# Two-layer conditioned decoder trunk with mixed attention and gated convolutional MLP

A Trainium2 kernel in raw Bass, and a series of changes to it. Each change is traced through the code, then its result is given.

The kernel runs a two-layer decoder on 256 tokens of width 2048, with each engine's instruction stream written by hand and ordered against the others by semaphores. The GpSimd queue loads the modulation matrix `w_mod` in chunks of eight pieces, into the four slots of `mraw` and, for some early chunks, into borrowed buffers. For each chunk ScalarE writes the products of piece 0 into `macc` and counts them on `mod_first`; VectorE adds pieces 1 to 7, fourteen products counted on `mod_acc`, and TensorE reduces the sum. Projection weights come through `raw` on the sync queue and are used there or split into `w_hi` and `w_lo` for three-product matmuls. Landing semaphores order data before use, and the consumers' counters order each reuse of a slot.

## The inputs

The reference program's inputs, by name, type and shape:

~~~text
x: float32 [1, 256, 2048]
c: float32 [1, 2048]
w_mod: float32 [2, 2048, 12288]
b_mod: float32 [2, 12288]
norm_gain: float32 [2, 2, 2048]
w_attn_in: float32 [1, 2048, 6152]
b_forget: float32 [1, 8]
w_attn_out: float32 [1, 2048, 2048]
w_pool: float32 [1, 4, 512, 512]
pool_scale: float32 [1, 2048]
w_up: float32 [2, 2048, 11264]
conv_w: float32 [2, 3, 11264]
conv_b: float32 [2, 11264]
w_down: float32 [2, 5632, 2048]
final_gain: float32 [2048]
~~~

## The kernel

This version passes the check below. Parts that the changes do not touch are left out, as marked.

~~~python
from contextlib import ExitStack
import concourse.bass as bass
from concourse import mybir
ALU = mybir.AluOpType
ACT = mybir.ActivationFunctionType
F32 = mybir.dt.float32
F32R = mybir.dt.float32r
AX_X = mybir.AxisListType.X
P = 128
NEG = -1.0e30
EPS = 1e-6
ds = bass.ds
def decoder_trunk(nc, x, c, w_mod, b_mod, norm_gain, w_attn_in, b_forget, w_attn_out, w_pool,
                  pool_scale, w_up, conv_w, conv_b, w_down, final_gain, out):
    _, SEQ, D = x.shape
    LAYERS = w_mod.shape[0]
    F2 = w_up.shape[2]
    FF = F2 // 2
    NF = b_forget.shape[1]
    HD = 128
    QT = SEQ // P
    KT = D // P
    FT = FF // P
    FT2 = 2 * FT
    assert SEQ == 256 and D == 2048 and LAYERS == 2 and NF == 8 and FT == 44
    SCALE = float(HD) ** -0.5
    NH = D // HD
    NSB = NH - NF
    UNIT_K, UNIT_N = 4, 512
    Q_QKV, Q_OUT, Q_UP, Q_DOWN = 12, 4, 2 * FT // 4, FT // 4
    QUAD_OUT = Q_QKV
    QUAD_FFN = [Q_QKV + Q_OUT, Q_QKV + Q_OUT + Q_UP + Q_DOWN + 1]
    QUAD_POOL = QUAD_FFN[1] - 1
    QUADS = QUAD_FFN[1] + Q_UP + Q_DOWN
    UNITS = 4 * QUADS
    START = 24
    H0 = START
    BLOCKS = [(0, 4), (4, 4), (8, 3)]
    G_OUT = Q_QKV
    G_FFN = [G_OUT + 4, G_OUT + 4 + 2 * 11 + 12 + 4]
    G_POOL = G_FFN[1] - 4
    CHUNKS = w_mod.shape[2] // 512
    SH1, SC1, G1, SH2, SC2, G2 = [16 * n for n in range(6)]
    with ExitStack() as ctx:
        def sb(name, shape, dt=F32):
            return ctx.enter_context(nc.sbuf_tensor(name, shape, dt))
        def sem(name):
            return ctx.enter_context(nc.semaphore(name))
        x_tok = sb("x_tok", [P, QT, D])
        h_hi = sb("h_hi", [P, KT, SEQ], F32R)
        h_lo = sb("h_lo", [P, KT, SEQ], F32R)
        g_at = nc.sbuf_base
        g_hi = sb("g_hi", [P, 16, SEQ], F32R)
        g_lo = sb("g_lo", [P, 16, SEQ], F32R)
        early = nc.alloc_sbuf_tensor_at("early", [P, 8, 2, 512], F32, offset=g_at)
        held1 = nc.alloc_sbuf_tensor_at("held1", [P, 12 * SEQ], F32, offset=g_at + 4 * 4 * SEQ)
        held0 = nc.alloc_sbuf_tensor_at("held0", [P, 12 * SEQ], F32, offset=g_at + 4 * 20 * SEQ)
        raw = sb("raw", [P, 4, UNIT_K * UNIT_N])
        w_hi = sb("w_hi", [P, 4, 2, UNIT_N], F32R)
        w_lo = sb("w_lo", [P, 4, 2, UNIT_N], F32R)
        mraw = sb("mraw", [P, 4, 2, 512])
        macc = sb("macc", [P, 2, 2, 512])
        prm = sb("prm", [P, 11 * P])
        mods = sb("mods", [P, LAYERS * 96])
        amul = sb("amul", [P, 2 * LAYERS, KT])
        gps = sb("gps", [P, KT])
        cond = sb("cond", [P, KT])
# ... lines 68 to 86 left out
        ps = ctx.enter_context(nc.psum_tensor("ps", [P, 8, 512], F32))
# ... lines 88 to 97 left out
        K_OF, Q_OF, V_OF = (kT, k1, kT, k3), (qT, q1, qT, qT), (vv, v1, vv, vv)
# ... lines 99 to 101 left out
        zs = work[:, 0:2048].rearrange("p (b a n) -> p b a n", b=2, a=QT)
        xn = work[:, 0:2048].rearrange("p (s a n) -> p s a n", s=2, a=QT)
        tmpn = work[:, 2048:3072].rearrange("p (t n) -> p t n", t=4)
        junk = work[:, 2048:3072].rearrange("p (a n) -> p a n", a=QT)
        gated = work[:, 3072:4096].rearrange("p (a n) -> p a n", a=QT)
        grow_out = work[:, 0:2048]
        grow_mlp = work[:, 4096:6144]
        o_tok = raw[:, 0:2, :]
        CWcol = lambda l, i: (3 + 3 * l + i) * P
        CBcol = lambda l: (9 + l) * P
        GAIN, PSC, FGAIN = 16, 80, 96
        def mod_slot(c_all, j):
            if isinstance(c_all, int) and c_all < 2 and j >= 4:
                return early[:, 4 * c_all + j - 4]
            if extra(c_all, j):
                if j == 7:
                    return pmat[:, 0:3, :].rearrange("p g n -> p (g n)")[:, 0:1024].rearrange("p (k n) -> p k n", k=2)
                return work[:, 1024 * (j - 1):1024 * j].rearrange("p (k n) -> p k n", k=2)
            return mraw[:, j % 4]
        def extra(c_all, j):
            return isinstance(c_all, int) and 2 <= c_all < 8 and j >= 5
        def mod_landing(c_all, j):
            if isinstance(c_all, int) and c_all < 2:
                return (early_landed[4 * c_all + j - 4], 16) if j >= 4 else (mod_landed[j], 16 * c_all + 16)
            if isinstance(c_all, int) and c_all < 8:
                if extra(c_all, j):
                    return extra_landed[j - 5], 16 * (c_all - 1)
                if 1 <= j < 4:
                    return mod_landed[j], 16 * c_all + 16
            elif j % 4:
                return mod_landed[j % 4], 32 * c_all + 16 * (j // 4) - 112
            return mod_landed[j % 4], 32 * c_all + 16 * (j // 4) - 16
        def bank_tile(g2, t):
            return ps[:, 2 * g2 + t // 2, (t % 2) * 256:(t % 2) * 256 + 256]
        def pool_bank(gr, a):
            return ps[:, 4 + 2 * (gr % 2) + a, :]
        ROWS = [112, 96, 96] + [FT2] * 8
        XD = [0, 0, 24, 32, 56]
        T_BANKS = {1: ((2, 3), (4, 5), (6, 7), (2, 3)), 2: ((4, 5), (6, 7), (4, 5), (6, 7)),
                   3: ((2, 3), (4, 5), (6, 7), (2, 3))}
        GATE_BANKS = {0: (4, 5, 6, 4), 1: (4, 5, 6, 4), 2: (4, 5, 6, 7), 3: (4, 5, 6, 7), 4: (4, 5, 6, 7)}
        s_c = sem("c_landed")
        s_prm = sem("prm_landed")
        s_x = sem("x_landed")
        s_wf = sem("wf_landed")
        raw_landed = [sem(f"raw_landed{n}") for n in range(4)]
        mod_landed = [sem(f"mod_landed{n}") for n in range(4)]
        early_landed = [sem(f"early_landed{n}") for n in range(8)]
        extra_landed = [sem(f"extra_landed{n}") for n in range(3)]
        consts = sem("consts")
        c_t = sem("c_transposed")
        prm_t = sem("prm_transposed")
        prm_ready = sem("prm_ready")
        x_t = sem("x_transposed")
        x_copied = sem("x_copied")
        cond_s = sem("cond_silu")
        hi_ready = sem("hi_ready")
        lo_ready = sem("lo_ready")
        sub_used = sem("sub_used")
        bank0_free = sem("bank0_free")
        bank1_free = sem("bank1_free")
        mod_first = sem("mod_first")
        mod_acc = sem("mod_acc")
        mod_added = sem("mod_added")
        mod_red = sem("mod_reduced")
# ... lines 167 to 210 left out
        SCHED = {}
        for hg in range(4):
            base = 24 + 8 * hg
            if hg == 0:
                a, b, o = [1, 1, 3, 4], [3, 4, 5, 6], [5, 6, 8, 9]
            elif hg < 3:
                a, b, o = [0, 1, 3, 4], [2, 3, 5, 6], [4, 5, 7, 8]
            else:
# ... lines 219 to 222 left out
        ORDER = {"z": 0, "c": 1, "o": 2}
        for v in SCHED.values():
            v.sort(key=lambda s: (ORDER[s[0]], s[1]))
        ALLOC = {}
# ... lines 227 to 230 left out
        def att_bank(key):
            return ps[:, 4 + ALLOC[key] % 3, 0:384]
        def out_bank(n):
            return ps[:, 4 if n in (13, 15) else 7, 0:256]
        assert ALLOC[("c", 13)] % 3 == 0
        def weights_buf(n):
            return att[:, 4 + (n % 2 if n < NSB else n % 4), :]
        def qkv_unit(pos):
            if pos < START:
                return (pos // 6 + pos % 6 // 3) % 2, "kqv"[pos % 3], pos // 6
            hg, j = divmod(pos, 12)
            return hg, "kqv"[j // 4], j % 4
        def part_first(pos):
            return pos % 6 >= 3 or pos < 6
        def part_last(pos):
            return pos % 6 < 3 or pos >= 18
        def qkv_done(pos):
            return pos // 4 if START <= pos < 48 and pos % 4 == 3 else None
        def split_at(q, j):
            u = 4 * q + j
            if isinstance(u, int) and u < START:
                n = 3 * (u // 6) + u % 6 - 3
                return 2 * n, 2 * n
            return 8 * q + 2 * j - H0, 2 * j
        def slots_used(q, j, h):
            u = 4 * q + j
            if isinstance(u, int) and u < START:
                n = 3 * (u // 6) + u % 6 - 5
                return None if n < 0 else 2 * (6 * (n // 3) + 3 + n % 3) + h + 1
            return 8 * q + 2 * j + h - 3
        OUT_UNITS = [(0, 0), (0, 1), (0, 2), (1, 0), (1, 1), (1, 2), (0, 3), (1, 3)] + \
                    [(cg, ks) for cg in (2, 3) for ks in range(4)]
        def first_chunk(s):
            return 4 * (s % 2) + s // 2
        POS0 = 18
        CH_MLP = 20
        COST = {"z": (1.0, 0.65), "c": (0.55, 1.08), "o": (0.35, 0.65)}
        COST_F = {"z": (1.9, 1.55), "c": (0.45, 0.33), "o": (0.35, 0.65)}
        FREE = {}
# ... lines 270 to 275 left out
        MOD_AT = {pos: [] for pos in range(POS0, 64)}
# ... lines 277 to 285 left out
        def mod_at(pos):
            return MOD_AT[pos]
        MOD_SUM = {}
# ... lines 289 to 295 left out
        def o_before(pos):
            return sum(1 for q in SCHED if q < pos for s in SCHED[q] if s[0] == "o")
        MODS = {pos: 8 + sum(1 for p in range(pos) if mod_sum_at(p) is not None) for pos in range(64)}
        STEPS = []
# ... lines 300 to 304 left out
        WORK = ([0.0] + [1.33] * 6 + [2.2]) * (44 - CH_MLP)
        MLP_AT, MLP_SUM = {}, {}
# ... lines 307 to 316 left out
        assert len(WORK) == 0 and max(MLP_SUM) < len(STEPS)
        def mlp_step(quad, j):
            return 4 * (quad - QUAD_FFN[0]) + j
        C_IDENT, C_ONES = 2, 3
        C_MASKS = C_ONES + 6 + 2 + 6
        C_POOL = C_MASKS + sum(1 + (2 << gr) - 1 + 4 + 2 for gr in range(4))
        block = ctx.enter_context(nc.Block())
        @block.sync
        def _(sp):
            def rows(v):
                return v.rearrange("(r p) -> r p", p=P)
            sp.dma_start(prow[0:KT, 0:P], rows(c[0])).then_inc(s_c, 16)
            sp.wait_ge(mod_landed[0], 16)
            sp.dma_start(x_tok[:, :, :], x[0].rearrange("(a p) n -> p a n", p=P)).then_inc(s_x, 16)
            sp.dma_start(prow[PSC:PSC + KT, 0:P], rows(pool_scale[0])).then_inc(s_prm, 16)
            sp.dma_start(prow[FGAIN:FGAIN + KT, 0:P], rows(final_gain)).then_inc(s_prm, 16)
            sp.dma_start(prow[GAIN:GAIN + 64, 0:P],
                         norm_gain.rearrange("l a (r p) -> (l a r) p", p=P)).then_inc(s_prm, 16)
            for l in range(LAYERS):
                sp.dma_start(prow[0:96, (1 + l) * P:(2 + l) * P], rows(b_mod[l])).then_inc(s_prm, 16)
                for i in range(3):
                    sp.dma_start(prow[0:FT2, CWcol(l, i):CWcol(l, i) + P], rows(conv_w[l, i])).then_inc(s_prm, 16)
                sp.dma_start(prow[0:FT2, CBcol(l):CBcol(l) + P], rows(conv_b[l])).then_inc(s_prm, 16)
            def load(q, j, src):
                if isinstance(q, int) and q == 0:
                    sp.wait_ge(mod_acc, (22, 24, 26, 26)[j])
                    if j >= 2:
                        sp.wait_ge(x_t, 8)
                elif isinstance(q, int) and 4 * q + j < START + 4:
                    u = 4 * q + j - 4
                    if u % 6 >= 3:
                        sp.wait_ge(lo_ready, split_at(u // 4, u % 4)[0] + 2)
                    else:
                        sp.wait_ge(sub_used, 2 * u + 2)
                else:
                    sp.wait_ge(lo_ready, 8 * q + 2 * j - 6 - H0)
                sp.dma_start(raw[:, j % 4, :].rearrange("p (k n) -> p k n", k=UNIT_K),
                             src.rearrange("(k p) n -> p k n", p=P)).then_inc(raw_landed[j % 4], 16)
            for pos in range(48):
                if pos == 4:
                    with nc.allow_non_contiguous_dma("the eight forget columns, the bias on every partition"):
                        sp.dma_start(wf[:, :, :], w_attn_in[0, :, 3 * D:3 * D + NF]
                                     .rearrange("(k p) n -> p k n", p=P)).then_inc(s_wf, 16)
                        sp.dma_start(bfb[:, :], b_forget[0:1, :].to_broadcast([P, NF])).then_inc(s_wf, 16)
                hg, kind, ks = qkv_unit(pos)
                col = {"q": 0, "k": D, "v": 2 * D}[kind] + 512 * hg
# ... lines 363 to 366 left out
            for l in range(LAYERS):
# ... lines 368 to 371 left out
                for g0, n in BLOCKS:
                    with sp.Fori(0, n) as i:
                        for half in range(2):
                            for ks in range(4):
# ... lines 376 to 378 left out
                    if n == 4:
                        with sp.Fori(0, 4) as i:
                            for ks in range(4):
                                load(q + i, ks, w_down[l, 512 * (g0 + ks):512 * (g0 + ks) + 512, ds(512 * i, 512)])
# ... lines 383 to 390 left out
            for b in range(8):
                k0, a = 4 * (b // 2), b % 2
                sp.wait_ge(y_ready, b + 1)
                sp.dma_start(out[0, a * P:(a + 1) * P, k0 * P:(k0 + 4) * P],
                             o_tok[:, a, k0 * P:(k0 + 4) * P]).then_inc(s_out, 16)
            sp.wait_ge(s_out, 16 * 8)
        @block.gpsimd
        def _(pool):
            steps = [0]
            def const(ins):
                ins.then_inc(consts, 1)
                steps[0] += 1
            def select(t, cmp, fill, base, cm, step):
                pool.wait_ge(consts, steps[0])
                const(pool.affine_select(out=t, in_=t, compare_op=cmp, fill=fill, base=base,
                                         pattern=[[step, t.shape[-1]]], channel_multiplier=cm))
            def land(l, c_l, j, slot, landed):
                pool.dma_start(slot, w_mod[l, 256 * j:256 * j + 256, ds(512 * c_l, 512)]
                               .rearrange("(k p) n -> p k n", p=P)).then_inc(landed, 16)
            def early_piece(c_all, c_l, j):
                if isinstance(c_all, int) and c_all == 2 or j in (0, 4):
                    if j < 5:
                        piece(0, c_all, c_l, j)
                        return
                    pool.wait_ge(prm_t, 3)
                else:
                    pool.wait_ge(mod_acc, 14 * c_all + 2 * j - 14)
                land(0, c_l, j, mod_slot(2, j), extra_landed[j - 5] if j >= 5 else mod_landed[j])
            def piece(l, c_all, c_l, j):
                if j < 4:
                    if not (isinstance(c_all, int) and c_all == 0):
                        pool.wait_ge(mod_acc, 14 * c_all + 2 * j - 6)
                elif j == 4:
                    pool.wait_ge(mod_first, 2 * c_all + 2)
                else:
                    pool.wait_ge(mod_acc, 14 * c_all + 2 * j - 8)
                land(l, c_l, j, mraw[:, j % 4], mod_landed[j % 4])
            def pieces(l, c0, c1):
                with pool.Fori(c0, c1) as i:
                    for j in range(8):
                        piece(l, i + l * CHUNKS, i, j)
            def first_piece(c_all, j):
                if c_all and j == 0:
                    pool.wait_ge(mod_first, 2 * c_all)
                elif c_all and j < 4:
                    pool.wait_ge(mod_acc, 14 * c_all + 2 * j - 14)
                land(0, first_chunk(c_all), j, mod_slot(c_all, j),
                     early_landed[4 * c_all + j - 4] if j >= 4 and c_all < 2 else mod_landed[j])
            for j in range(2):
                first_piece(0, j)
            const(pool.memset(ident[:, :], 0.0))
            select(ident[:, :], ALU.not_equal, 1.0, 0, 1, -1)
            assert steps[0] == C_IDENT
            for j in range(2, 8):
                first_piece(0, j)
            const(pool.memset(ones[:, :], 1.0))
            assert steps[0] == C_ONES
            for j in range(8):
                first_piece(1, j)
            for j in range(4):
                first_piece(2, j)
            for j in (5, 6, 7, 4):
                early_piece(2, first_chunk(2), j)
            for ch in (3,):
                for j in range(8):
                    early_piece(ch, first_chunk(ch), j)
            with pool.Fori(2, 4) as i:
                for odd in range(2):
                    for j in range(8):
                        early_piece(2 * i + odd, i + 4 * odd, j)
            for t, v in ((negones, -1.0), (negtri, -1.0), (tri, 1.0), (keep, 1.0), (drop, 0.0), (dropf, 0.0)):
                const(pool.memset(t[:, :], v))
            select(negtri[:, :], ALU.is_ge, 0.0, 0, 1, -1)
            select(tri[:, :], ALU.is_ge, 0.0, 0, -1, 1)
            for c0 in (0, 256):
                select(keep[:, c0:c0 + P], ALU.is_gt, 0.0, 0, -1, 1)
# ... lines 467 to 469 left out
            def pool_matrix(gr, part):
                w = 2 << gr
                if part == 0:
                    const(pool.memset(pmat[:, gr, :], 1.0 / w))
                    for t in range(w - 1):
                        pool.wait_ge(consts, steps[0])
                        const(pool.memset(pmat[:, gr, t:t + 1], 1.0 / (t + 1)))
                elif part < 3:
                    c0, c1 = ((0, 256), (256, 384))[part - 1]
                    select(pmat[:, gr, c0:c1], ALU.is_ge, 0.0, 0, -1, 1)
                    select(pmat[:, gr, c0:c1], ALU.is_ge, 0.0, w - 1, 1, -1)
                else:
                    for c0 in (0, 256):
                        pool.wait_ge(consts, steps[0])
                        const(pool.tensor_tensor(pmat[:, gr, c0:c0 + P], pmat[:, gr, c0:c0 + P], ident[:, :],
                                                 ALU.subtract))
            pieces(0, 8, 9)
            for gr in range(4):
                for j in range(8):
                    piece(0, 9 + gr, 9 + gr, j)
                    if j % 2:
                        pool_matrix(gr, j // 2)
# ... lines 492 to 495 left out
        def _(pe):
            mm = nc.tensor.matmul
            def sub(q, j, h, k, last_half, first, act_hi, act_lo, g2):
                low, s0 = split_at(q, j)
                pe.wait_ge(lo_ready, low + h + 1)
                s = (s0 + h) % 4
                for kk in range(2):
                    for t in range(4):
                        o = bank_tile(g2, t)
                        wh, wl = (w[:, s, kk, t * P:(t + 1) * P] for w in (w_hi, w_lo))
                        ah, al = act_hi[:, k + kk, :], act_lo[:, k + kk, :]
                        st = first and kk == 0 and t % 2 == 0
                        mm(o, wh, ah, start=st, stop=False, skip_group_check=True)
                        mm(o, wh, al, start=False, stop=False, skip_group_check=True)
                        i = mm(o, wl, ah, start=False, stop=last_half and kk == 1, skip_group_check=True)
                i.then_inc(sub_used, 1)
            def unit(q, j, k0, first, last, act_hi, act_lo, g2, h_need=None):
                for h in range(2):
                    if h_need is not None:
                        pe.wait_ge(hlo_ready, h_need + k0 + 2 * h + 2)
                    sub(q, j, h, k0 + 2 * h, last and h == 1, first and h == 0, act_hi, act_lo, g2)
            def unit_tok(q, j, k0, first, last, act_hi, act_lo, g2, h_need=None):
                for h in range(2):
                    if h_need is not None:
# ... lines 520 to 523 left out
                    for kk in range(2):
                        k = k0 + 2 * h + kk
                        for a in range(QT):
                            o = ps[:, 2 * g2 + a, :]
                            ah, al = (w[:, k, a * P:(a + 1) * P] for w in (act_hi, act_lo))
                            st = first and h == 0 and kk == 0
                            sp_ = last and h == 1 and kk == 1
                            mm(o, ah, w_hi[:, s, kk, :], start=st, stop=False)
# ... lines 532 to 534 left out
            def unit_raw(pos):
                hg, kind, ks = qkv_unit(pos)
                slot, j = "kqv".index(kind), pos % 4
                pe.wait_ge(raw_landed[j], 16 * (pos // 4 + 1))
                for kk in range(UNIT_K):
# ... lines 540 to 552 left out
            def group_slot_free(g):
                pe.wait_ge(bank0_free, g - 1)
                pe.wait_ge(bank1_free, g - 1)
            def mod_sum(c_all, a, o_written):
                pe.wait_ge(mod_added, c_all + 1)
                if not (isinstance(c_all, int) and c_all == 0):
                    pe.wait_ge(mod_ready, c_all)
                if o_written:
# ... lines 561 to 676 left out
            def forget_sums():
                pe.wait_ge(f_dve, 2)
                mm(ps[:, 6, 0:NF], tri[:, :], nls[:, 0, :], start=True, stop=True)
                mm(ps[:, 6, NF:2 * NF], ones[:, :], nls[:, 0, :], start=True, stop=False)
                mm(ps[:, 6, NF:2 * NF], tri[:, :], nls[:, 1, :], start=False, stop=True).then_inc(f_done, 1)
# ... lines 682 to 748 left out
            def mlp(l):
# ... lines 750 to 752 left out
                def chunk_sum(quad, j):
                    c = MLP_SUM.get(mlp_step(quad, j)) if l == 0 else None
                    if c is not None:
                        mod_sum(c, (c + 1) % 2, NH)
                for g0, n in BLOCKS:
                    last_block = n == 3
                    def up_pair(i):
                        first = isinstance(i, int) and i == g0 == 0
                        for half in range(2):
# ... lines 762 to 764 left out
                            for ks in range(4):
                                if l == 0:
                                    chunk_sum(q + 2 * i + half, ks)
                                unit(q + 2 * i + half, ks, 4 * ks, ks == 0, ks == 3, h_hi, h_lo, half,
                                     h_need=KT * nm)
                                if first and half == 0 and ks < 2:
                                    transposes(nm, ks + 2)
                        if l == 1 and g0 == 0:
# ... lines 773 to 776 left out
                    else:
                        if g0 == 0:
                            up_pair(0)
                        with pe.Fori(int(g0 == 0), n) as i:
                            up_pair(i)
                    q += 2 * n
# ... lines 783 to 812 left out
            def pool_project(gr):
                group_slot_free(G_POOL + gr)
                unit_tok(QUAD_POOL, gr, 4 * gr, True, True, h_hi, h_lo, gr % 2, h_need=2 * KT)
# ... lines 816 to 843 left out
        def _(act):
            def A(o, i, f, **kw):
                return nc.scalar.activation(o, i, f, **kw)
            def split(q, j):
                act.wait_ge(raw_landed[j % 4], 16 * (q + j // 4 + 1))
                for h in range(2):
                    if slots_used(q, j, h) is not None:
                        act.wait_ge(sub_used, slots_used(q, j, h))
                    A(w_hi[:, (split_at(q, j)[1] + h) % 4, :, :],
                      raw[:, j % 4, h * 1024:(h + 1) * 1024].rearrange("p (k n) -> p k n", k=2),
                      ACT.Copy).then_inc(hi_ready, 1)
            def first_products(c_all, a, red):
                act.wait_ge(*mod_landing(c_all, 0))
                if red is not None:
                    act.wait_ge(mod_red, red)
                for kk in range(2):
                    A(macc[:, a, kk, :], mraw[:, 0, kk, :], ACT.Copy,
                      scale=cond[:, kk:kk + 1]).then_inc(mod_first, 1)
            def squares(n, cg):
                for a in range(QT):
                    if n == 0:
                        act.wait_ge(s_x, 16)
                    else:
                        act.wait_ge(x_done, XD[n] + 2 * cg + a + 1)
                        act.wait_ge(sq_ready, 8 * n + 2 * cg + a - 1)
                    A(raw[:, 2 + a, 512 * cg:512 * cg + 512] if n == 0 else junk[:, a, :],
                      x_tok[:, a, 512 * cg:512 * cg + 512], ACT.Square,
                      accum_out=ssq[:, n, a, cg:cg + 1]).then_inc(sq_ready, 1)
            def root(n):
                act.wait_ge(ms_ready, n + 1)
                A(nrm[:, n, 2, :], nrm[:, n, 1, :], ACT.Sqrt).then_inc(rt_ready, 1)
            def sqrt_table():
                A(scrap[:, :], ones[:, 0:1], ACT.Sqrt)
            def gate_copy(nth, cg):
                row = grow_out if nth == 0 else grow_mlp
                act.wait_ge(gate_fill, 4 * nth + cg + 1)
                A(row[:, 512 * cg:512 * cg + 512], ps[:, GATE_BANKS[nth][cg], :], ACT.Copy).then_inc(gate_ready, 1)
            def normalized(n, c):
                if c >= 2:
                    act.wait_ge(x_t, 8 * n + 2 * c - 2)
                A(xn[:, c % 2, 1, :], x_tok[:, 1, 512 * c:512 * c + 512], ACT.Copy,
                  scale=nrm[:, n, 3, 1:2]).then_inc(xn_act, 1)
            def modulate(n, tiles=range(KT)):
                for t in tiles:
                    act.wait_ge(t_ready, n * KT + t + 1)
                    A(h_hi[:, t, :], tmpn[:, t % 4, :] if n else xnT[:, t, :], ACT.Copy).then_inc(hhi_ready, 1)
            act.wait_ge(c_t, 1)
            A(cond[:, :], ps[:, 7, 0:KT], ACT.Silu).then_inc(cond_s, 1)
            act.wait_ge(cond_s, 1)
            first_products(0, 1, None)
            first_products(1, 0, None)
            for cg in range(4):
                squares(0, cg)
            root(0)
            for b, (n0, n1) in enumerate(((0, 4), (4, 8), (8, 11))):
                act.wait_ge(prm_t, b + 1)
                for k in range(n0, n1):
                    i = A(prm[:, k * P:k * P + ROWS[k]], ps[:, 4 + b, (k - n0) * P:(k - n0) * P + ROWS[k]],
                          ACT.Copy)
                i.then_inc(prm_ready, 1)
            for b in range(8):
                act.wait_ge(x_t, b + 1)
                A(xnT[:, 2 * b:2 * b + 2, :].rearrange("p a n -> p (a n)"), ps[:, b % 4, :],
                  ACT.Copy).then_inc(x_copied, 1)
            def part_copy(pos):
                hg, kind, ks = qkv_unit(pos)
                dst, at = (held0, held1)[hg], 1024 * "kqv".index(kind)
                act.wait_ge(sub_used, 2 * pos + 2)
                for b in range(2):
                    A(dst[:, at + 512 * b:at + 512 * b + 512], ps[:, 2 * "kqv".index(kind) + b, :], ACT.Copy,
                      scale=SCALE if kind == "q" else 1.0).then_inc(part_out, 1)
            def start_split(pos):
                split(pos // 4, pos % 4)
            for cq in range(3):
                first_products(2 * cq + 2, 1, 2 * cq + 1)
                modulate(0, range(4 * cq, 4 * cq + 4))
                start_split(6 * cq + 3)
# ... lines 921 to 923 left out
                if cq < 2:
                    part_copy(6 * cq + 1)
                first_products(2 * cq + 3, 0, 2 * cq + 2)
                if cq < 2:
                    part_copy(6 * cq + 2)
# ... lines 929 to 940 left out
            def softmax_exp(n):
                f = n - NSB
                act.wait_ge(bias_ready, f + 1)
                for a, (lo, hi) in enumerate(((0, P), (P, 384))):
                    A(att[:, f % 4, lo:hi], att[:, f % 4, lo:hi], ACT.Exp, bias=fst[:, 2, f, a:a + 1],
                      accum_out=fst[:, 3, f, a:a + 1]).then_inc(p_exp, 1)
            def softmax_scale(n):
                f = n - NSB
                act.wait_ge(rsum_ready, f + 1)
                act.wait_ge(p_exp, 2 * f + 2)
                for a, (lo, hi) in enumerate(((0, P), (P, 384))):
                    i = A(att[:, f % 4, lo:hi], att[:, f % 4, lo:hi], ACT.Copy, scale=fst[:, 4, f, a:a + 1])
                i.then_inc(p_ready, 1)
            def stick_weights(n):
                act.wait_ge(att_free, ALLOC[("z", n)] + 1)
                A(weights_buf(n), weights_buf(n), ACT.Exp).then_inc(w_ready, 1)
            def head_hi(n):
                act.wait_ge(o_done, n + 1)
                A(g_hi[:, n, :], out_bank(n), ACT.Copy).then_inc(o_hi, 1)
            def attention_steps(pos):
# ... lines 961 to 967 left out
                for kind, n in SCHED.get(pos, []):
                    if kind == "z":
                        (softplus_tail if n < NSB else softmax_exp)(n)
                    elif kind == "c" and n < NSB:
                        stick_weights(n)
                    elif kind == "o":
                        head_hi(n)
            def attention_ends(pos):
                for kind, n in SCHED.get(pos, []):
                    if kind == "z" and n >= NSB:
                        softmax_scale(n)
            for pos in range(POS0, 64):
# ... lines 980 to 985 left out
                for ch, j in mod_at(pos):
                    if j == 0:
                        first_products(ch, (ch + 1) % 2, ch - 1)
                if START - 3 <= pos + 2 < 65:
                    split((pos + 2) // 4, (pos + 2) % 4)
                attention_ends(pos)
                g = qkv_done(pos)
                if g is not None:
# ... lines 994 to 996 left out
                    if kind == "v":
                        act.wait_ge(o_done, 8 * hg - 12)
                    elif (hg, kind) != (3, "k"):
                        act.wait_ge(z_done, 8 * hg - 12)
                    for b, bank_free in enumerate((bank0_free, bank1_free)):
# ... lines 1002 to 1042 left out
            def conv_last_tap(l, used, dst, first_tile, slot, need):
                act.wait_ge(sub_used, used)
                act.wait_ge(gg_ready, need)
                for t in range(4):
                    A(dst[:, t, :], bank_tile(slot, t), ACT.Identity,
                      scale=prm[:, ds(first_tile + CWcol(l, 2) + t, 1)],
                      bias=prm[:, ds(first_tile + CBcol(l) + t, 1)]).then_inc(conv_act, 1)
# ... lines 1050 to 1052 left out
                def chunk_first(quad, j):
                    for c, p in MLP_AT[mlp_step(quad, j)] if l == 0 else ():
                        if p == 0:
                            first_products(c, (c + 1) % 2, c - 1)
# ... lines 1057 to 1121 left out
        def _(dve):
            V = nc.vector
            steps = [0]
            def step(ins):
                ins.then_inc(dve_step, 1)
                steps[0] += 1
                dve.wait_ge(dve_step, steps[0])
            def split(q, j, halves=(0, 1)):
                for h in halves:
# ... lines 1131 to 1135 left out
                    V.tensor_tensor(w_lo[:, s, :, :],
                                    raw[:, j % 4, h * 1024:(h + 1) * 1024].rearrange("p (k n) -> p k n", k=2),
                                    w_hi[:, s, :, :].bitcast(F32), ALU.subtract).then_inc(lo_ready, 1)
            def piece(c_all, j, a):
                if j:
                    dve.wait_ge(*mod_landing(c_all, j))
                    for kk in range(2):
                        k = 2 * j + kk
                        if j == 1:
                            dve.wait_ge(mod_first, 2 * c_all + kk + 1)
                        else:
                            dve.wait_ge(mod_acc, 14 * c_all + k - 3)
                        V.scalar_tensor_tensor(macc[:, a, kk, :], mod_slot(c_all, j)[:, kk, :], cond[:, k:k + 1],
                                               macc[:, a, kk, :], ALU.mult, ALU.add).then_inc(mod_acc, 1)
                if j == 7:
                    dve.wait_ge(mod_acc, 14 * c_all + 14)
                    V.tensor_tensor(macc[:, a, 0, :], macc[:, a, 0, :], macc[:, a, 1, :],
                                    ALU.add).then_inc(mod_added, 1)
            def mod_bias(c_all, l, c_l):
                dve.wait_ge(mod_red, c_all + 1)
                V.tensor_tensor(mods[:, ds(4 * c_l + 96 * l, 4)], ps[:, 7, 256:260],
                                prm[:, ds(P * (1 + l) + 4 * c_l, 4)], ALU.add).then_inc(mod_ready, 1)
            def norm_stats(n):
                dve.wait_ge(sq_ready, 8 * n + 8)
                step(V.reduce_sum(nrm[:, n, 0, :], ssq[:, n, :, :], AX_X))
                V.tensor_scalar(nrm[:, n, 1, :], nrm[:, n, 0, :], 1.0 / D, EPS, ALU.mult, ALU.add).then_inc(ms_ready, 1)
            def norm_rstd(n):
                dve.wait_ge(rt_ready, n + 1)
                V.reciprocal(nrm[:, n, 3, :], nrm[:, n, 2, :]).then_inc(rn_ready, 1)
                dve.wait_ge(rn_ready, n + 1)
            def norm_gain_vec(n, k0=0, k1=KT):
                l, m = n // 2, n % 2
                dve.wait_ge(mod_ready, k1 // 2 if n == 0 else 24 * l + (20 if m else 8))
                sc = 96 * l + (SC2 if m else SC1)
                step(V.tensor_scalar(amul[:, n, k0:k1], mods[:, sc + k0:sc + k1], 1.0, None, ALU.add))
                step(V.tensor_tensor(amul[:, n, k0:k1], amul[:, n, k0:k1],
                                     prm[:, GAIN + KT * n + k0:GAIN + KT * n + k1], ALU.mult))
            def normalized(n, c):
                if c >= 2:
                    dve.wait_ge(x_t, 8 * n + 2 * c - 2)
                V.tensor_scalar(xn[:, c % 2, 0, :], x_tok[:, 0, 512 * c:512 * c + 512], nrm[:, n, 3, 0:1], None,
                                ALU.mult).then_inc(xn_dve, 1)
            def shift_at(n):
                return 96 * (n // 2) + (SH2 if n % 2 else SH1)
# ... lines 1180 to 1192 left out
            def h_rest(n, t):
                dve.wait_ge(t_ready, n * KT + t + 1)
                dve.wait_ge(hhi_ready, n * KT + t + 1)
                V.tensor_tensor(h_lo[:, t, :], tmpn[:, t % 4, :] if n else xnT[:, t, :],
                                h_hi[:, t, :].bitcast(F32), ALU.subtract).then_inc(hlo_ready, 1)
            def modulate(n, tiles):
                for t in tiles:
                    scaled(n, t)
                    if t > tiles[0]:
                        h_rest(n, t - 1)
                h_rest(n, tiles[-1])
            def residual(g, used, slot, row, col, gates, before):
# ... lines 1205 to 1211 left out
                for a in range(QT):
                    dve.wait_ge((bank0_free, bank1_free)[a], g + 1)
                    V.tensor_tensor(x_tok[:, a, ds(col, 512)], x_tok[:, a, ds(col, 512)], gated[:, a, :],
                                    ALU.add).then_inc(x_done, 1)
            def part_add(pos):
                hg, kind, ks = qkv_unit(pos)
                slot = "kqv".index(kind)
                kept = (held0, held1)[hg][:, 1024 * slot:1024 * slot + 1024]
                dst = work[:, 1024 * slot:1024 * slot + 1024] if pos > 20 else kept
                dve.wait_ge(sub_used, 2 * pos + 2)
                if pos > 20:
                    dve.wait_ge(hhi_ready, KT)
                for b in range(2):
                    done = part_out if pos < 18 else (bank0_free, bank1_free)[b]
                    V.scalar_tensor_tensor(dst[:, 512 * b:512 * b + 512], ps[:, 2 * slot + b, :],
                                           SCALE if kind == "q" else 1.0, kept[:, 512 * b:512 * b + 512],
                                           ALU.mult, ALU.add).then_inc(done, 1)
            def start_split(pos):
                split(pos // 4, pos % 4)
            dve.wait_ge(cond_s, 1)
            for ch in range(8):
                first = 6 * (ch // 2 - 1)
                for j in range(8):
                    piece(ch, j, (ch + 1) % 2)
                    if ch == 1 and j == 2:
                        norm_stats(0)
                    if ch == 1 and j == 3:
                        norm_rstd(0)
                        for a in range(QT):
                            V.tensor_scalar(xn_first[:, a, :], x_tok[:, a, :], nrm[:, 0, 3, a:a + 1], None,
                                            ALU.mult).then_inc(xn0_ready, 1)
                    if ch % 2 and j == 6:
                        if ch == 1:
                            dve.wait_ge(prm_ready, 3)
                        mod_bias(ch - 1, 0, first_chunk(ch - 1))
                    if ch >= 2:
                        if ch % 2 == 0 and j == 1:
                            for t in range(2 * ch - 4, 2 * ch):
                                h_rest(0, t)
                        if (ch % 2, j) in ((0, 5), (0, 7), (1, 4)):
                            start_split(first + 3 + ((0, 5), (0, 7), (1, 4)).index((ch % 2, j)))
                        if ch >= 6 and (ch % 2, j) in ((0, 6), (1, 0), (1, 3)):
                            part_add(first + ((0, 6), (1, 0), (1, 3)).index((ch % 2, j)))
                if ch % 2:
                    cq = ch // 2
                    mod_bias(ch, 0, first_chunk(ch))
                    norm_gain_vec(0, 4 * cq, 4 * cq + 4)
                    for t in range(4 * cq, 4 * cq + 4):
                        scaled(0, t)
            for t in range(12, KT):
                h_rest(0, t)
            def stick_softplus(n):
                spn = att[:, 2 + n % 2, :]
                dve.wait_ge(l_ready, n + 1)
                if n >= 2:
# ... lines 1267 to 1269 left out
            def stick_exponent(n):
                dve.wait_ge(cum_done, n + 1)
                if n >= 2:
                    dve.wait_ge(o_done, n - 1)
                V.scalar_tensor_tensor(weights_buf(n), att_bank(("z", n)), 0.0, drop[:, :],
                                       ALU.min, ALU.add).then_inc(att_free, 1)
            def softmax_bias(n):
# ... lines 1277 to 1279 left out
                if f >= 4:
                    dve.wait_ge(cum_done, n - 3)
                elif f >= 2:
                    dve.wait_ge(cum_done, NSB)
                V.tensor_tensor(pb, att_bank(("z", n)), dropf[:, :], ALU.add).then_inc(att_free, 1)
# ... lines 1285 to 1290 left out
            def softmax_rsum(n):
                f = n - NSB
                dve.wait_ge(p_exp, 2 * f + 2)
                V.reciprocal(fst[:, 4, f, :], fst[:, 3, f, :]).then_inc(rsum_ready, 1)
            def take_flipped(n):
                dve.wait_ge(cum_done, n + 1)
                dve.wait_ge(o_done, max(n - 3, NSB))
                V.tensor_copy(weights_buf(n), att_bank(("c", n))).then_inc(att_free, 1)
            def head_lo(n):
                dve.wait_ge(o_hi, n + 1)
                V.tensor_tensor(g_lo[:, n, :], out_bank(n), g_hi[:, n, :].bitcast(F32),
                                ALU.subtract).then_inc(o_lo, 1)
# ... lines 1303 to 1332 left out
            def attention_ends(pos):
                for kind, n in SCHED.get(pos, []):
                    if kind == "z" and n < NSB:
                        stick_softplus(n)
                    elif kind == "z":
                        softmax_rsum(n)
            dve.wait_ge(consts, C_MASKS)
            for pos in range(POS0, 64):
# ... lines 1341 to 1345 left out
                for ch, j in mod_at(pos):
                    piece(ch, j, (ch + 1) % 2)
                if START - 3 <= pos + 2 < 65:
                    split((pos + 2) // 4, (pos + 2) % 4)
                attention_ends(pos)
                if pos < START:
                    part_add(pos)
                n = pos - 48
                if n == 15:
# ... lines 1355 to 1376 left out
                def chunk_pieces(quad, j):
                    for c, p in MLP_AT[mlp_step(quad, j)] if l == 0 else ():
                        piece(c, p, (c + 1) % 2)
                def chunk_bias(quad, j):
                    c = MLP_SUM.get(mlp_step(quad, j)) if l == 0 else None
                    if c is not None:
                        mod_bias(c, c // CHUNKS, c % CHUNKS)
# ... lines 1384 to 1514 left out
_INS = ["x", "c", "w_mod", "b_mod", "norm_gain", "w_attn_in", "b_forget", "w_attn_out", "w_pool",
        "pool_scale", "w_up", "conv_w", "conv_b", "w_down", "final_gain"]
def kernel(**inputs):
# ... lines 1518 to 1523 left out
    for name in _INS:
        a = np.ascontiguousarray(inputs[name])
        arrays[f"in_{name}"] = a
        args.append(nc.dram_tensor(f"in_{name}", a.shape, mb.dt.from_np(a.dtype), kind="ExternalInput").ap())
    shape = tuple(inputs["x"].shape)
    args.append(nc.dram_tensor("out_0", shape, mb.dt.from_np(np.dtype("float32")), kind="ExternalOutput").ap())
# ... lines 1530 to 1533 left out
~~~

## The check

Each version is built for the chip and then run in the instruction-level simulator with its race detector on. The run must end, and the outputs must be finite and agree with the reference within bounds. A version can fail by a data race (a PSUM bank conflict among them), a semaphore race, a deadlock, NaN or inf, wrong values, a read of memory that it has not written, or a refusal by the build. The simulator fills memory that was never written with NaN and refuses most reads of bytes that still belong to an earlier tile.

## Change 1, to the kernel above

This one passes the check and is taken as given; a later change starts from it.

~~~diff
--- before.py
+++ after.py
@@ -52,7 +52,6 @@
         g_at = nc.sbuf_base
         g_hi = sb("g_hi", [P, 16, SEQ], F32R)
         g_lo = sb("g_lo", [P, 16, SEQ], F32R)
-        early = nc.alloc_sbuf_tensor_at("early", [P, 8, 2, 512], F32, offset=g_at)
         held1 = nc.alloc_sbuf_tensor_at("held1", [P, 12 * SEQ], F32, offset=g_at + 4 * 4 * SEQ)
         held0 = nc.alloc_sbuf_tensor_at("held0", [P, 12 * SEQ], F32, offset=g_at + 4 * 20 * SEQ)
         raw = sb("raw", [P, 4, UNIT_K * UNIT_N])
@@ -111,8 +110,6 @@
         CBcol = lambda l: (9 + l) * P
         GAIN, PSC, FGAIN = 16, 80, 96
         def mod_slot(c_all, j):
-            if isinstance(c_all, int) and c_all < 2 and j >= 4:
-                return early[:, 4 * c_all + j - 4]
             if extra(c_all, j):
                 if j == 7:
                     return pmat[:, 0:3, :].rearrange("p g n -> p (g n)")[:, 0:1024].rearrange("p (k n) -> p k n", k=2)
@@ -121,16 +118,14 @@
         def extra(c_all, j):
             return isinstance(c_all, int) and 2 <= c_all < 8 and j >= 5
         def mod_landing(c_all, j):
-            if isinstance(c_all, int) and c_all < 2:
-                return (early_landed[4 * c_all + j - 4], 16) if j >= 4 else (mod_landed[j], 16 * c_all + 16)
             if isinstance(c_all, int) and c_all < 8:
                 if extra(c_all, j):
                     return extra_landed[j - 5], 16 * (c_all - 1)
-                if 1 <= j < 4:
-                    return mod_landed[j], 16 * c_all + 16
+                if c_all >= 2 and 1 <= j < 4:
+                    return mod_landed[j], 16 * c_all + 48
             elif j % 4:
-                return mod_landed[j % 4], 32 * c_all + 16 * (j // 4) - 112
-            return mod_landed[j % 4], 32 * c_all + 16 * (j // 4) - 16
+                return mod_landed[j % 4], 32 * c_all + 16 * (j // 4) - 80
+            return mod_landed[j % 4], 32 * c_all + 16 * (j // 4) + 16
         def bank_tile(g2, t):
             return ps[:, 2 * g2 + t // 2, (t % 2) * 256:(t % 2) * 256 + 256]
         def pool_bank(gr, a):
@@ -146,7 +141,6 @@
         s_wf = sem("wf_landed")
         raw_landed = [sem(f"raw_landed{n}") for n in range(4)]
         mod_landed = [sem(f"mod_landed{n}") for n in range(4)]
-        early_landed = [sem(f"early_landed{n}") for n in range(8)]
         extra_landed = [sem(f"extra_landed{n}") for n in range(3)]
         consts = sem("consts")
         c_t = sem("c_transposed")
@@ -326,7 +320,6 @@
             def rows(v):
                 return v.rearrange("(r p) -> r p", p=P)
             sp.dma_start(prow[0:KT, 0:P], rows(c[0])).then_inc(s_c, 16)
-            sp.wait_ge(mod_landed[0], 16)
             sp.dma_start(x_tok[:, :, :], x[0].rearrange("(a p) n -> p a n", p=P)).then_inc(s_x, 16)
             sp.dma_start(prow[PSC:PSC + KT, 0:P], rows(pool_scale[0])).then_inc(s_prm, 16)
             sp.dma_start(prow[FGAIN:FGAIN + KT, 0:P], rows(final_gain)).then_inc(s_prm, 16)
@@ -339,7 +332,7 @@
                 sp.dma_start(prow[0:FT2, CBcol(l):CBcol(l) + P], rows(conv_b[l])).then_inc(s_prm, 16)
             def load(q, j, src):
                 if isinstance(q, int) and q == 0:
-                    sp.wait_ge(mod_acc, (22, 24, 26, 26)[j])
+                    sp.wait_ge(mod_acc, (18, 24, 26, 26)[j])
                     if j >= 2:
                         sp.wait_ge(x_t, 8)
                 elif isinstance(q, int) and 4 * q + j < START + 4:
@@ -429,29 +422,18 @@
                 with pool.Fori(c0, c1) as i:
                     for j in range(8):
                         piece(l, i + l * CHUNKS, i, j)
-            def first_piece(c_all, j):
-                if c_all and j == 0:
-                    pool.wait_ge(mod_first, 2 * c_all)
-                elif c_all and j < 4:
-                    pool.wait_ge(mod_acc, 14 * c_all + 2 * j - 14)
-                land(0, first_chunk(c_all), j, mod_slot(c_all, j),
-                     early_landed[4 * c_all + j - 4] if j >= 4 and c_all < 2 else mod_landed[j])
-            for j in range(2):
-                first_piece(0, j)
             const(pool.memset(ident[:, :], 0.0))
             select(ident[:, :], ALU.not_equal, 1.0, 0, 1, -1)
             assert steps[0] == C_IDENT
-            for j in range(2, 8):
-                first_piece(0, j)
+            for j in range(4):
+                piece(0, 0, 0, j)
             const(pool.memset(ones[:, :], 1.0))
             assert steps[0] == C_ONES
+            for j in range(4, 8):
+                piece(0, 0, 0, j)
             for j in range(8):
-                first_piece(1, j)
-            for j in range(4):
-                first_piece(2, j)
-            for j in (5, 6, 7, 4):
-                early_piece(2, first_chunk(2), j)
-            for ch in (3,):
+                piece(0, 1, first_chunk(1), j)
+            for ch in (2, 3):
                 for j in range(8):
                     early_piece(ch, first_chunk(ch), j)
             with pool.Fori(2, 4) as i:
@@ -891,7 +873,6 @@
             A(cond[:, :], ps[:, 7, 0:KT], ACT.Silu).then_inc(cond_s, 1)
             act.wait_ge(cond_s, 1)
             first_products(0, 1, None)
-            first_products(1, 0, None)
             for cg in range(4):
                 squares(0, cg)
             root(0)
@@ -901,6 +882,7 @@
                     i = A(prm[:, k * P:k * P + ROWS[k]], ps[:, 4 + b, (k - n0) * P:(k - n0) * P + ROWS[k]],
                           ACT.Copy)
                 i.then_inc(prm_ready, 1)
+            first_products(1, 0, None)
             for b in range(8):
                 act.wait_ge(x_t, b + 1)
                 A(xnT[:, 2 * b:2 * b + 2, :].rearrange("p a n -> p (a n)"), ps[:, b % 4, :],
@@ -1233,9 +1215,9 @@
                 first = 6 * (ch // 2 - 1)
                 for j in range(8):
                     piece(ch, j, (ch + 1) % 2)
-                    if ch == 1 and j == 2:
+                    if ch == 0 and j == 6:
                         norm_stats(0)
-                    if ch == 1 and j == 3:
+                    if ch == 0 and j == 7:
                         norm_rstd(0)
                         for a in range(QT):
                             V.tensor_scalar(xn_first[:, a, :], x_tok[:, a, :], nrm[:, 0, 3, a:a + 1], None,
~~~

## Change 2, on top of change 1

This one passes the check and is taken as given; some later changes start from it.

~~~diff
--- before.py
+++ after.py
@@ -141,6 +141,7 @@
         s_wf = sem("wf_landed")
         raw_landed = [sem(f"raw_landed{n}") for n in range(4)]
         mod_landed = [sem(f"mod_landed{n}") for n in range(4)]
+        early_landed = [sem(f"early_landed{n}") for n in range(8)]
         extra_landed = [sem(f"extra_landed{n}") for n in range(3)]
         consts = sem("consts")
         c_t = sem("c_transposed")
@@ -320,6 +321,7 @@
             def rows(v):
                 return v.rearrange("(r p) -> r p", p=P)
             sp.dma_start(prow[0:KT, 0:P], rows(c[0])).then_inc(s_c, 16)
+            sp.wait_ge(mod_landed[0], 16)
             sp.dma_start(x_tok[:, :, :], x[0].rearrange("(a p) n -> p a n", p=P)).then_inc(s_x, 16)
             sp.dma_start(prow[PSC:PSC + KT, 0:P], rows(pool_scale[0])).then_inc(s_prm, 16)
             sp.dma_start(prow[FGAIN:FGAIN + KT, 0:P], rows(final_gain)).then_inc(s_prm, 16)
@@ -1222,7 +1224,7 @@
                         for a in range(QT):
                             V.tensor_scalar(xn_first[:, a, :], x_tok[:, a, :], nrm[:, 0, 3, a:a + 1], None,
                                             ALU.mult).then_inc(xn0_ready, 1)
-                    if ch % 2 and j == 6:
+                    if ch % 2 and j == 4:
                         if ch == 1:
                             dve.wait_ge(prm_ready, 3)
                         mod_bias(ch - 1, 0, first_chunk(ch - 1))
@@ -1230,10 +1232,10 @@
                         if ch % 2 == 0 and j == 1:
                             for t in range(2 * ch - 4, 2 * ch):
                                 h_rest(0, t)
-                        if (ch % 2, j) in ((0, 5), (0, 7), (1, 4)):
-                            start_split(first + 3 + ((0, 5), (0, 7), (1, 4)).index((ch % 2, j)))
-                        if ch >= 6 and (ch % 2, j) in ((0, 6), (1, 0), (1, 3)):
-                            part_add(first + ((0, 6), (1, 0), (1, 3)).index((ch % 2, j)))
+                        if (ch % 2, j) in ((0, 3), (0, 6), (1, 4)):
+                            start_split(first + 3 + ((0, 3), (0, 6), (1, 4)).index((ch % 2, j)))
+                        if ch >= 6 and (ch % 2, j) in ((0, 4), (0, 7), (1, 2)):
+                            part_add(first + ((0, 4), (0, 7), (1, 2)).index((ch % 2, j)))
                 if ch % 2:
                     cq = ch // 2
                     mod_bias(ch, 0, first_chunk(ch))
~~~

## Change 3, on top of change 2

~~~diff
--- before.py
+++ after.py
@@ -141,7 +141,6 @@
         s_wf = sem("wf_landed")
         raw_landed = [sem(f"raw_landed{n}") for n in range(4)]
         mod_landed = [sem(f"mod_landed{n}") for n in range(4)]
-        early_landed = [sem(f"early_landed{n}") for n in range(8)]
         extra_landed = [sem(f"extra_landed{n}") for n in range(3)]
         consts = sem("consts")
         c_t = sem("c_transposed")
@@ -321,7 +320,6 @@
             def rows(v):
                 return v.rearrange("(r p) -> r p", p=P)
             sp.dma_start(prow[0:KT, 0:P], rows(c[0])).then_inc(s_c, 16)
-            sp.wait_ge(mod_landed[0], 16)
             sp.dma_start(x_tok[:, :, :], x[0].rearrange("(a p) n -> p a n", p=P)).then_inc(s_x, 16)
             sp.dma_start(prow[PSC:PSC + KT, 0:P], rows(pool_scale[0])).then_inc(s_prm, 16)
             sp.dma_start(prow[FGAIN:FGAIN + KT, 0:P], rows(final_gain)).then_inc(s_prm, 16)
@@ -334,7 +332,7 @@
                 sp.dma_start(prow[0:FT2, CBcol(l):CBcol(l) + P], rows(conv_b[l])).then_inc(s_prm, 16)
             def load(q, j, src):
                 if isinstance(q, int) and q == 0:
-                    sp.wait_ge(mod_acc, (18, 24, 26, 26)[j])
+                    sp.wait_ge(mod_acc, (22, 24, 26, 26)[j])
                     if j >= 2:
                         sp.wait_ge(x_t, 8)
                 elif isinstance(q, int) and 4 * q + j < START + 4:
~~~

The change deletes `early_landed` and the sync queue's wait on `mod_landed[0]`, and raises the `mod_acc` threshold for the first load into `raw` from 18 to 22. Two things are to be checked: whether `mod_acc` reaches 22 without anything that needs `raw_landed[0]` from that load, and whether the `x_tok` load needs no ordering beyond what `s_x` gives its readers.

A chunk gives 14 products, so `mod_acc` 18 ends chunk 1's piece 2 and 22 ends its piece 4. Between them VectorE runs only pieces 3 and 4; `mod_bias` at `j` 4 comes after the 22nd product. Those pieces need `mod_landed[3]` 48 and `mod_landed[0]` 64. GpSimd issues those landings after waits for `mod_acc` 14 and `mod_first` 4.

Both are true by the 18th product, since piece 1 had already waited for `mod_first` 3 and 4. Thus the step from 18 to 22 adds no dependence on `raw_landed[0]`. The four thresholds, 22, 24, 26, 26, still never fall in the sync queue's order, and all lie below the 28 that ends chunk 1.

`squares(0, cg)` waits for `s_x` 16, and `xn_first` is filled after `norm_rstd(0)`, which waits for `root(0)` behind those squares on ScalarE. `x_tok` is a separate allocation from the `mraw[:, 0]` that the deleted wait observed. `mod_landing`, `piece` and `early_piece` name only `mod_landed` and `extra_landed`, so removing `early_landed` leaves nothing undefined.

Verdict: it passes the check.

Result: the version passed the check.

## Change 4, to the kernel above

~~~diff
--- before.py
+++ after.py
@@ -435,7 +435,7 @@
                 elif c_all and j < 4:
                     pool.wait_ge(mod_acc, 14 * c_all + 2 * j - 14)
                 land(0, first_chunk(c_all), j, mod_slot(c_all, j),
-                     early_landed[4 * c_all + j - 4] if j >= 4 and c_all < 2 else mod_landed[j])
+                     early_landed[j - 4] if j >= 4 and c_all < 2 else mod_landed[j])
             for j in range(2):
                 first_piece(0, j)
             const(pool.memset(ident[:, :], 0.0))
@@ -445,11 +445,11 @@
                 first_piece(0, j)
             const(pool.memset(ones[:, :], 1.0))
             assert steps[0] == C_ONES
-            for j in range(8):
+            for j in (0, 4, 5, 6, 7, 1, 2, 3):
                 first_piece(1, j)
             for j in range(4):
                 first_piece(2, j)
-            for j in (5, 6, 7, 4):
+            for j in range(4, 8):
                 early_piece(2, first_chunk(2), j)
             for ch in (3,):
                 for j in range(8):
~~~

The change indexes `early_landed` by `j - 4` for both early chunks in `first_piece`, and reorders the landings of chunks 1 and 2 on the GpSimd queue. Two things are to be checked: whether each semaphore and count that `mod_landing` returns is reached by the landing it stands for, and whether the reordered `mod_first` and `mod_acc` waits can all be met in queue order.

For chunk 0 piece 4, `mod_landing` returns `early_landed[0]` and 16. With the index `j - 4`, chunk 1's piece 4 increments that semaphore too, up to 32. Between the two landings GpSimd has only the wait for `mod_first` 2 in front of chunk 1's piece 0; that shows that chunk 0's piece 0 was read, not that its piece 4 has arrived. Both copies can be in flight. The Trainium skill, "DMA: Bandwidth & Descriptors", states that each of 16 engines posts its own +1, so increments of the later copy can fill the count. VectorE's wait for 16 can pass while `early[:, 0]` is still incomplete, on the chip too.

Chunk 1's pieces 1 to 3 wait for `mod_acc` 2, 4 and 6, products of chunk 0's pieces 1 to 3. Chunk 2's wait for `mod_first` 4 and `mod_acc` 16, 18, 20, and its piece 4 for `mod_first` 6. The reordering itself closes no circle.

A second fault remains: `early_landed[4]`, awaited for chunk 1's piece 4, is never incremented. VectorE reaches chunk 0's ambiguous wait first.

Verdict: it fails with a semaphore race.

Result: the version failed with a semaphore race.

~~~text
SemaphoreRace: DVE (I-16612) waits for semaphore $112 early_landed0 >= 16, which can be met by Pool (I-961) (incremented it to 16) and also by Pool (I-968) (incremented it to 32): on hardware the wait may pass after either.
~~~

## Change 5, on top of change 2

~~~diff
--- before.py
+++ after.py
@@ -141,7 +141,6 @@
         s_wf = sem("wf_landed")
         raw_landed = [sem(f"raw_landed{n}") for n in range(4)]
         mod_landed = [sem(f"mod_landed{n}") for n in range(4)]
-        early_landed = [sem(f"early_landed{n}") for n in range(8)]
         extra_landed = [sem(f"extra_landed{n}") for n in range(3)]
         consts = sem("consts")
         c_t = sem("c_transposed")
@@ -321,7 +320,6 @@
             def rows(v):
                 return v.rearrange("(r p) -> r p", p=P)
             sp.dma_start(prow[0:KT, 0:P], rows(c[0])).then_inc(s_c, 16)
-            sp.wait_ge(mod_landed[0], 16)
             sp.dma_start(x_tok[:, :, :], x[0].rearrange("(a p) n -> p a n", p=P)).then_inc(s_x, 16)
             sp.dma_start(prow[PSC:PSC + KT, 0:P], rows(pool_scale[0])).then_inc(s_prm, 16)
             sp.dma_start(prow[FGAIN:FGAIN + KT, 0:P], rows(final_gain)).then_inc(s_prm, 16)
@@ -875,6 +873,7 @@
             A(cond[:, :], ps[:, 7, 0:KT], ACT.Silu).then_inc(cond_s, 1)
             act.wait_ge(cond_s, 1)
             first_products(0, 1, None)
+            first_products(1, 0, None)
             for cg in range(4):
                 squares(0, cg)
             root(0)
~~~

The change deletes `early_landed` and the sync queue's wait on `mod_landed[0]`, and adds a call of `first_products(1, 0, None)` ahead of the `squares(0, cg)` loop. Two things are to be checked: whether the increments of `mod_first` match the counts its waiters expect, and whether every write of `macc[:, 0]` by `first_products` reads the intended `mraw[:, 0]` piece and precedes that chunk's accumulation.

Each `first_products` call raises `mod_first` by 2. The version it starts from already calls `first_products(1, 0, None)` after the `prm` copies, so chunk 1 now raises it from 2 to 4 and again to 6. GpSimd's `piece` for chunk 1, `j` 4 waits for 4, which should mean that `mraw[:, 0]` has been read. The first call satisfies it while the second stands behind eight squares, `root(0)` and three `prm_t` waits.

The landing before it waits for `mod_acc` 14, a product that follows `norm_stats(0)` and its eight `sq_ready`. Piece 4 is therefore ordered after the squares, but after nothing later on ScalarE. The second call waits for `mod_landed[0]` 48, already reached by piece 0, and reads `mraw[:, 0, kk, :]` while piece 4 may be written there.

`macc[:, 0]` is exposed as well: VectorE's piece 1 starts on `mod_first` 3, so the second call can overwrite its sums. VectorE must first pass `norm_rstd(0)` and two 2048-column `xn_first` writes, whereas GpSimd needs only product 14, so the `mraw` conflict comes first.

Verdict: it fails with a data race.

Result: the version failed with a data race.

~~~text
RaceCondition: Single-core race (core 0)
WRITE(mraw) without proper synchronization with prior op READ(mraw) which is Activation instruction #26, but this WRITE is only synchronized with Activation instructions through #13. The current op is SDMA packets on SWDGE queue 0 (qPoolDynamic) engines 0,1,2,3,4,5,6,7,8,9,10,11,12,13,14,15 (#12 on engine 0).
Prior Instruction I-13731 : ACT Activation wait:S[mod_landed0]>=48 out=[dt.float32@macc_set:[[2048, 128], [1, 512]]] in=[dt.float32@mraw_set:[[4096, 128], [1, 512]], 0, dt.float32@cond_set:[[16, 128], [1, 1]], 0] func=ActivationFunctionType.Copy  update:S[mod_first]++1
[cut]
~~~
